# A change to a kernel

A Trainium2 kernel in Tile. Each change is traced through the code before it is run; then its result is given, and at the end why.

## The inputs

From the reference program:

~~~python
D_MODEL = 1024
BATCH = 1
SEQ = 512
DEPTH = 2
HEAD_DIM = 64
MIX_WIDTH = D_MODEL
ATT_Q_HEADS = (MIX_WIDTH // 2) // HEAD_DIM
ATT_KV_HEADS = 2
ATT_GROUP = ATT_Q_HEADS // ATT_KV_HEADS
ATT_WIDTH = ATT_Q_HEADS * HEAD_DIM
ATT_KV_WIDTH = ATT_KV_HEADS * HEAD_DIM
WINDOW = 128
BLOCK = 128
RWKV_HEADS = (MIX_WIDTH // 4) // HEAD_DIM
RWKV_WIDTH = RWKV_HEADS * HEAD_DIM
DECAY_LORA = 64
ICLR_LORA = 64
GATE_LORA = 128
RWKV_GN_EPS = 64e-5
CONV_WIDTH = MIX_WIDTH - ATT_WIDTH - RWKV_WIDTH
CONV_K = 3
ATT_PROJ_WIDTH = ATT_WIDTH + 2 * ATT_KV_WIDTH
RWKV_SIZES = (RWKV_WIDTH, RWKV_WIDTH, RWKV_WIDTH, DECAY_LORA, ICLR_LORA, GATE_LORA)
RWKV_PROJ_WIDTH = 3 * RWKV_WIDTH + DECAY_LORA + ICLR_LORA + GATE_LORA
CONV_PROJ_WIDTH = 3 * CONV_WIDTH
PROJ_WIDTH = ATT_PROJ_WIDTH + RWKV_PROJ_WIDTH + CONV_PROJ_WIDTH
D_FF = 2816
N_MOD = 9
EPS = 1e-6
kernel_name = "hymba_style_hybrid_swa_rwkv7_shortconv_macaron_adaln"
_drawn_inputs = setup_inputs
def setup_inputs(seed: int = 0) -> dict:
    key = jax.random.key(seed)
    ks = iter(jax.random.split(key, 32))
    nrm = lambda shape, s: jax.random.normal(next(ks), shape, jnp.float32) * s
    L, D = DEPTH, D_MODEL
    return {
        'x': nrm((BATCH, SEQ, D), 1.0),
        'c': nrm((BATCH, D), 1.0),
        'w_ada': nrm((L, D, N_MOD * D), 0.1 * D ** -0.5),
        'b_ada': nrm((L, N_MOD * D), 0.01),
        'g_ffn1': 1.0 + nrm((L, D), 0.05),
        'w_ffn1_in': nrm((L, D, 2 * D_FF), D ** -0.5),
        'w_ffn1_out': nrm((L, D_FF, D), D_FF ** -0.5),
        'g_mix': 1.0 + nrm((L, D), 0.05),
        'w_mix_in': nrm((L, D, PROJ_WIDTH), D ** -0.5),
        'w_mix_out': nrm((L, MIX_WIDTH, D), MIX_WIDTH ** -0.5),
        'att_q_gain': 1.0 + nrm((L, HEAD_DIM), 0.05),
        'att_k_gain': 1.0 + nrm((L, HEAD_DIM), 0.05),
        'att_sinks': nrm((L, ATT_Q_HEADS), 1.0),
        'rwkv_mu': jax.random.uniform(next(ks), (L, RWKV_PROJ_WIDTH), jnp.float32),
        'rwkv_w0': jax.random.uniform(next(ks), (L, RWKV_WIDTH), jnp.float32, -6.0, -1.0),
        'rwkv_w_w2': nrm((L, DECAY_LORA, RWKV_WIDTH), 0.1 * DECAY_LORA ** -0.5),
        'rwkv_a0': nrm((L, RWKV_WIDTH), 0.1),
        'rwkv_a_w2': nrm((L, ICLR_LORA, RWKV_WIDTH), 0.1 * ICLR_LORA ** -0.5),
        'rwkv_g_w2': nrm((L, GATE_LORA, RWKV_WIDTH), GATE_LORA ** -0.5),
        'rwkv_k_k': 1.0 + nrm((L, RWKV_WIDTH), 0.1),
        'rwkv_k_a': 1.0 + nrm((L, RWKV_WIDTH), 0.1),
        'rwkv_r_k': nrm((L, RWKV_HEADS, HEAD_DIM), 0.1),
        'rwkv_gn_w': 1.0 + nrm((L, RWKV_WIDTH), 0.05),
        'rwkv_gn_b': nrm((L, RWKV_WIDTH), 0.01),
        'conv_w': nrm((L, CONV_K, CONV_WIDTH), CONV_K ** -0.5),
        'g_ffn2': 1.0 + nrm((L, D), 0.05),
        'w_ffn2_in': nrm((L, D, 2 * D_FF), D ** -0.5),
        'w_ffn2_out': nrm((L, D_FF, D), D_FF ** -0.5),
    }
def setup_inputs(seed=0):
    import zlib
    import numpy as np
    out = dict(_drawn_inputs(seed))
    spreads = {}
    factors = {'att_q_gain': 6.777,
     'att_k_gain': 7.327,
     'att_sinks': 12.419,
     'rwkv_w_w2': 8.0,
     'rwkv_a0': 3.526,
     'rwkv_a_w2': 3.645,
     'rwkv_gn_w': 3.338,
     'rwkv_gn_b': 8.0}
    for name, (base, spread) in spreads.items():
        noise = np.random.default_rng([zlib.crc32(name.encode()), seed]).standard_normal(out[name].shape)
        drawn = base * np.exp(spread * noise) if base else spread * noise
        out[name] = __import__('jax').numpy.asarray(drawn.astype(out[name].dtype))
    for name, factor in factors.items():
        out[name] = (out[name] * factor).astype(out[name].dtype)
    return out
~~~

## The kernel

This version passes the check below. Parts that the changes do not touch are left out, as marked.

~~~python
import math
from contextlib import nullcontext
import concourse.bass as bass
import concourse.tile as tile
from concourse import mybir
from concourse._compat import with_exitstack
F32 = mybir.dt.float32
F32R = mybir.dt.float32r
I32 = mybir.dt.int32
AF = mybir.ActivationFunctionType
ALU = mybir.AluOpType
AXL = mybir.AxisListType
ORDER = mybir.DependencyInfo(mybir.DependencyClass.NoSync, mybir.DependencyReason.DATA)
SYNC = mybir.DependencyInfo(mybir.DependencyClass.Sync, mybir.DependencyReason.DATA)
P = 128
D = 1024
T = 512
L = 2
KD = D // P
FF = 2816
NF = FF // P
EPS = 1e-6
GN_EPS = 64e-5
NB = T // P
CH = 64
NC = T // CH
HB = math.exp(-0.5) / 2
BASE = 16
PAD = 24
GROUPS = ((0, 12), (12, 22))
STEP = 0.65
PACE = {"rwkv": 1.1, "att": 1.0, "LT": 1.0}
LOG = False
def _columns(spec):
    cols, n = {}, 0
    for name, w in spec:
        cols[name] = (n, n + w)
        n += w
    return cols, n
PAR, NPAR = _columns((
# ... lines 41 to 44 left out
CON, NCON = _columns((
# ... lines 46 to 49 left out
def trunk_kernel(ctx, tc, ins, out, layers=L, phases=("ffn1", "mix", "ffn2")):
    nc = tc.nc
    PSUM = bass.MemoryType.PSUM
    const = ctx.enter_context(tc.tile_pool(name="const", bufs=1))
    small_ = ctx.enter_context(tc.tile_pool(name="small", bufs=2))
    hp_ = ctx.enter_context(tc.tile_pool(name="hres", bufs=1))
    wp = ctx.enter_context(tc.tile_pool(name="wp", bufs=3))
    hnp = [ctx.enter_context(tc.tile_pool(name=n, bufs=KD)) for n in ("hnp", "hnp2")]
    sp = ctx.enter_context(tc.tile_pool(name="sp", bufs=2))
    ps = ctx.enter_context(tc.tile_pool(name="ps", bufs=4, space=PSUM))
    dram = ctx.enter_context(tc.tile_pool(name="dram", bufs=1, space=bass.MemoryType.DRAM))
    tt, stt, ts = nc.vector.tensor_tensor, nc.vector.scalar_tensor_tensor, nc.vector.tensor_scalar
    act, mm = nc.scalar.activation, nc.tensor.matmul
    def E(name="e", dt=F32):
        return sp.tile([P, T], dt, name=name, tag="e", bufs=4)
    BANKS = ("mm", "r0", "r1", "x")
    turn = [0]
    def psum(shape, name, tag="x"):
        return ps.tile(shape, F32, name=name, tag=tag, bufs=2)
    def psmm(tags=("mm",)):
        turn[0] += 1
        return psum([P, T], "ps_mm", tags[turn[0] % len(tags)])
    def weave(x):
        return x.rearrange("p (b a) -> p a b", b=2)
    def paired(acc):
        return acc.rearrange("p (a b) -> p a b", b=2)
    def inorder(x, parts=1):
        return x.rearrange("p (h b a) -> p h b a", h=parts, b=2) if parts > 1 else x.rearrange("p (b a) -> p b a", b=2)
    class Woven:
        def __init__(self, pt, parts=1):
            self.parts = parts
            how = ("p (h a b) -> p h b a", {"h": parts}) if parts > 1 else ("p (a b) -> p b a", {})
            self.view = pt.rearrange(how[0], b=2, **how[1])
        def like(self, x):
            return inorder(x, self.parts)
        def pieces(self, x):
            return [(self.view, self.like(x))] if self.parts == 1 else [(self.view[:, h], self.like(x)[:, h]) for h in range(self.parts)]
    def mm3(acc, w, k, x, sl, start, stop):
        wH, wL, xH, xL = w[0][:, k], w[1][:, k], weave(x[0][:, sl]), weave(x[1][:, sl])
        acc = paired(acc)
        mm(acc, wH, xH, start=start, stop=False)
        mm(acc, wH, xL, start=False, stop=False)
        latest["large"] = mm(acc, wL, xH, start=False, stop=stop)
    latest = {}
    def queue_behind(name):
        return tc.issue_after(latest[name].ins) if name in latest else nullcontext()
    def split(hi, lo, src, behind=None):
        a, d = behind or (None, None)
        with queue_behind(a):
            nc.scalar.copy(hi, src)
        with queue_behind(d):
            return nc.vector.tensor_sub(lo, src, hi.bitcast(F32))
    ALL = slice(0, T)
    HALVES = (slice(0, T // 2), slice(T // 2, T))
    rows = (slice(0, CH), slice(CH, P))
    cT = const.tile([P, KD], F32, name="cT")
    nc.sync.dma_start(cT, ins["cT"])
    con = const.tile([P, NCON], F32, name="con")
    nc.sync.dma_start(con[:, :P], ins["con"][:, :P])
    h = []
    for i in range(KD):
        t = hp_.tile([P, T], F32, name=f"h{i}")
        nc.sync.dma_start(t, ins["xT"][i])
        h.append(t)
    par = const.tile([P, L, NPAR], F32, name="par")
    nc.sync.dma_start(par, ins["par"])
    const.tile([P, PAD], F32, name="pad")
    cact = const.tile([P, KD], F32, name="cact")
    act(cact, cT, AF.Silu)
    ones_f = sp.tile([P, P], F32, name="ones_f", tag="e", bufs=4)
    nc.vector.memset(ones_f, 1.0)
    ones_r = const.tile([P, P], F32R, name="ones_r")
# ... lines 122 to 125 left out
    for name, v in (("eps", EPS), ("eps64", 64 * EPS), ("gneps", GN_EPS), ("nhb", -HB)):
        t = const.tile([P, 1], F32, name=f"v_{name}")
        nc.vector.memset(t, v)
        vals[name] = t
    def prm(l, name):
        a, b = PAR[name]
        return par[:, l, a:b]
    def cst(name):
        a, b = CON[name]
        return con[:, a:b]
    def rep(name, n):
        a = cst(name)
        return a.unsqueeze(1).to_broadcast([P, n, a.shape[1]])
    def rep2(name, n):
        a = cst(name)
        return a.unsqueeze(1).unsqueeze(1).to_broadcast([P, 2, n, a.shape[1]])
    mod = {}
    ada_turn = [0]
    todo = [(l, i, k) for l in range(layers) for i in range(9) for k in range(KD)][2 * KD :]
    def ada_dot(out_, w, crep):
        stt(w, w, 1.0, crep, ALU.mult, ALU.mult, accum_out=out_)
    def ada_crep(pool):
        c = pool.tile([P, D], F32, name="crep", tag="crep", bufs=1)
        nc.sync.dma_start(c, ins["crep"])
        act(c, c, AF.Silu)
        return c
    def ada_steps(pool, crep, n, behind=None):
        cols = []
        for l, i, k in todo[:n]:
            ada_turn[0] += 1
            w = pool.tile([P, D], F32, name="wada", tag=("first", "third", "sum1")[ada_turn[0] % 3], bufs=1)
            nc.gpsimd.dma_start(w, ins["wadaT"][l, i, k])
            cols.append(w)
        with tc.issue_after(behind.ins) if behind else nullcontext():
            for m, (w, (l, i, k)) in enumerate(zip(cols, todo)):
                if (l, i) not in mod:
                    mod[l, i] = const.tile([P, KD], F32, name=f"mod{l}_{i}")
                ada_dot(mod[l, i][:, k : k + 1], w, crep)
                k0 = k if m == 0 or k == 0 else k0
                if k == KD - 1 or m == len(todo[:n]) - 1:
                    v = mod[l, i][:, k0 : k + 1]
                    tt(v, v, prm(l, "b_ada")[:, i * KD + k0 : i * KD + k + 1], ALU.add)
        del todo[:n]
    def ada_until(pool, crep, l, i):
        while todo and todo[0] <= (l, i, KD - 1):
            ada_steps(pool, crep, 1)
    def new_ss():
        return sp.tile([P, T], F32, name="ss", tag="ss")
    def add_ss(ss, i, sl=ALL):
        if ss is None:
            return
        if i == 0:
            act(ss[:, sl], h[0][:, sl], AF.Square)
        else:
            sq = square(i, sl)
            latest["dve"] = tt(ss[:, sl], ss[:, sl], sq, ALU.add)
    def square(i, sl):
        sq = E("sq")[:, sl]
        latest["act"] = act(sq, h[i][:, sl], AF.Square)
        return sq
    def norm(l, g, ish, isc, ss):
        hn = [tuple(hnp[k // 4].tile([P, T], F32R, name=n, tag="hn") for n in ("hnH", "hnL")) for k in range(KD)]
        gm = small_.tile([P, KD], F32, name="gmod", tag="gmod")
        rstd = {}
        def scale(ks=slice(0, KD)):
            stt(gm[:, ks], mod[l, isc][:, ks], 1.0, prm(l, g)[:, ks], ALU.add, ALU.mult)
        def stats(sl, sqs):
            pt = psum([P, 2], "ps_ss")
            for b in range(2):
                cols = slice(b * P, (b + 1) * P)
                parts = [ss[:, sl][:, cols]] + [sq[:, cols] for sq in sqs]
                for n, x in enumerate(parts):
                    mm(pt[:, b : b + 1], x, ones[:, :1], start=n == 0, stop=n == len(parts) - 1)
            r = E("rstd")[:, :2]
            latest["act"] = act(r, pt, AF.Sqrt, bias=vals["eps"], scale=1.0 / D)
            latest["dve"] = nc.vector.reciprocal(r, r)
            rstd[sl.start] = r
        def spread(sl):
            r, pt = rstd[sl.start], psum([P, T // 2], "ps_rstd", "r0" if sl.start else "x")
            for b in range(2):
                mm(pt[:, b * P : (b + 1) * P], r[:, b : b + 1].to_broadcast([P, P]), cst("ident"), start=True, stop=True, is_transpose=True)
            rstd[sl.start] = pt
        def apply(sl, ks=range(KD)):
            for i in ks:
                a, b, sh = hn[i][0][:, sl], hn[i][1][:, sl], mod[l, ish][:, i : i + 1]
                t = E("hn_t")[:, : T // 2]
                stt(t, h[i][:, sl], gm[:, i : i + 1], rstd[sl.start], ALU.mult, ALU.mult)
                latest["act"] = latest["norm_act"] = act(a, t, AF.Identity, bias=sh)
                latest["dve"] = latest["norm_dve"] = stt(b, t, sh, a.bitcast(F32), ALU.add, ALU.subtract)
        return hn, scale, stats, spread, apply
    loads = []
    def load_w(src, n=KD, raw=None, pair=None, behind=None):
        w = raw or wp.tile([P, KD, P], F32, name="wraw", tag="wraw", bufs=2)
        wH, wL = pair or (wp.tile([P, KD, P], F32R, name=x, tag=x, bufs=4) for x in ("wH", "wL"))
        loads.append(nc.sync.dma_start(w[:, :n], src))
        split(wH[:, :n], wL[:, :n], w[:, :n], behind)
        return wH, wL
    def projector(srcs, hn, tags, pts=None, ahead=0, ready=(), first=("mm", "mm", "r1")):
        ws = list(ready)
        def fetch(n):
            places = {3: ("norm_act", "norm_dve"), 4: ("act", "dve")} if ready else {}
            ws.extend(load_w(s, behind=places.get(len(ws))) for s in srcs[len(ws) : n])
# ... lines 228 to 242 left out
        for n in range(n0, len(srcs)):
# ... lines 244 to 249 left out
            yield Woven(pt)
    def residual(pt, i, gate, ss, sl=ALL):
        hs = inorder(h[i][:, sl])
        done = stt(hs, Woven(pt).view, gate[:, i : i + 1], hs, ALU.mult, ALU.add)
        add_ss(ss, i, sl)
        return done
    def last_residual(pt, i, gate, ss, sl):
        residual(pt, i, gate, None, sl)
        return None if ss is None else square(i, sl)
    def ffn(l, w_in, w_pair, w_out, hn, im, ss, need, then, first, ready, coming):
        H2 = T // 2
        lo_, hi_ = HALVES
        with tc.tile_pool(name="act", bufs=1) as ap_:
            com = {n: tuple(ap_.tile([P, 4, H2], F32R, name=x, tag="com", bufs=8) for x in ("comH", "comL")) for n in ("P1", "P2", "T3", "T4")}
            n_first = 2 if first is None else 4
            tiles = (t for t in projector([w_in[l, j, g] for j in range(2 * n_first) for g in range(2)], hn, BANKS[:3], first, 1, ready) if t is not None)
            xs, waiting, done, after, second = {}, [], [None], [None], [None]
            def flush():
                for f in waiting:
                    done[0] = f()
                waiting.clear()
            def hl(w, add_to=None):
                pair = tuple(wp.tile([P, KD, P], F32R, name=x, tag=x, bufs=4) for x in ("wH", "wL"))
                parted = split(*pair, w)
                if add_to is not None:
                    with tc.issue_after(parted.ins):
                        tt(add_to, add_to, w, ALU.add)
                return pair
            def raw(src, tag=None):
                w = (ap_.tile if tag else wp.tile)([P, KD, P], F32, name=tag or "wraw", tag=tag or "wraw", bufs=1 if tag else 2)
                with tc.issue_after(after[0].ins) if after[0] else nullcontext():
                    nc.sync.dma_start(w, src)
                return w
            def plus(w, src):
                nc.gpsimd.dma_start(w, src, accum_op=ALU.add)
            def new_x(p):
                X = tuple(ap_.tile([P, 2, T], F32R, name=x, tag="act", bufs=12) for x in ("actH", "actL"))
                for i in range(2):
                    xs[2 * p + i] = tuple(x[:, i] for x in X)
                return X
            rows_, sums = [], {}
            def whole(n):
                for k in (2 * n, 2 * n + 4):
                    x = ap_.tile([P, 2, T], F32, name="x", tag="act", bufs=12)
                    for i in range(2):
                        tt(x[:, i], *(t.bitcast(F32) for t in hn[k + i]), ALU.add)
                    rows_.append(x)
            def combine(name):
# ... lines 298 to 300 left out
                q = sums["P2"] if name == "T4" else ap_.tile([P, 4, H2], F32, name="q", tag=tags[name], bufs=1)
# ... lines 302 to 315 left out
            def prod(pt, w, x, start):
                for i in range(2):
                    acc = paired(pt[:, i])
                    for k in range(4):
                        wH, wL = (t[:, 4 * i + k] for t in w)
                        xH, xL = weave(x[k][0]), weave(x[k][1])
                        mm(acc, wH, xH, start=start and i + k == 0, stop=False, skip_group_check=True)
                        mm(acc, wH, xL, start=False, stop=False, skip_group_check=True)
                        mm(acc, wL, xH, start=False, stop=k == 3, skip_group_check=True)
            def put(X, sl, x):
                nc.scalar.copy(X[0][:, :, sl], x)
                return tt(X[1][:, :, sl], x, X[0][:, :, sl].bitcast(F32), ALU.subtract)
            def pair_in(p):
                A = lambda g, kh: w_pair[l, p, g, kh]
                turns = ("r0", "r1") if p % 2 else ("r1", "r0")
                pD, pF, pG = (psum([P, 2, H2], n, t) for n, t in zip(("ps_d", "ps_f", "ps_g"), ("mm",) + turns))
                vD, vF, vG = (t.rearrange("p i (a b) -> p i b a", b=2) for t in (pD, pF, pG))
                flat = lambda t: t.rearrange("p i (b a) -> p i b a", b=2)
                X = new_x(p)
                half_ = lambda n: E(n).rearrange("p (i t) -> p i t", i=2)
                S = raw(A(1, 0), ("sum0", "sum1")[p % 2])
                plus(S, A(1, 1))
                with tc.issue_after(second[0].ins) if second[0] else nullcontext():
                    first_sum = hl(S)
                prod(pF, first_sum, P1, True)
                up = half_("up")
                nc.scalar.copy(flat(up), vF)
                a11 = raw(A(0, 0), "first")
                prod(pD, hl(a11, S), B11, True)
                s1 = half_("s1")
                copied = nc.scalar.copy(flat(s1), vD)
                flush()
                prod(pD, hl(S), P2, False)
                s2 = half_("s2")
                second[0] = nc.scalar.copy(flat(s2), vD)
                a12 = raw(A(0, 1))
                prod(pG, hl(a12, S), B21, True)
                gate = half_("gate")
                tt(flat(gate), vG, flat(s1), ALU.add)
                act(gate, gate, AF.Silu)
                S3 = raw(A(0, 0), "third")
                plus(S3, A(1, 0))
                prod(pD, hl(S3), T3, False)
                tt(flat(up), vD, flat(up), ALU.add)
                with tc.issue_after(copied.ins):
                    last = hl(S)
                prod(pF, last, B22, False)
                tt(flat(s2), vF, flat(s2), ALU.add)
                act(s2, s2, AF.Silu)
                tt(up, s2, up, ALU.mult)
                put(X, hi_, up)
                def rest():
                    prod(pD, hl(raw(A(1, 1))), T4, False)
                    tt(flat(gate), vD, flat(gate), ALU.mult)
                    return put(X, lo_, gate)
                waiting.append(rest)
            turn_ = [0]
            def pieces(i, g, j0, j1):
                n = (j1 - j0) // 2
                for k0 in (j0, j0 + n):
                    turn_[0] += 1
                    w = None
                    if g and (turn_[0] - 2 * KD - 1) % 6 > 1:
                        w = ap_.tile([P, KD, P], F32, name="wraw", tag="com", bufs=8)
                    elif not g and i < 7 and turn_[0] % 3 == 0:
                        w = ap_.tile([P, KD, P], F32, name="wraw", tag="sum0", bufs=1)
                    yield k0, n, load_w(w_out[l, i, :, k0 : k0 + n], n, w)
            when = {8 * (n_first == 4) + m: n for m, n in ((1, 0), (3, 1), (4, "P1"), (5, "P2"), (6, "T3"), (7, "T4"))}
            beside = lambda m: m in when and (combine if type(when[m]) is str else whole)(when[m])
            crep = ada_crep(ap_) if n_first == 4 else None
            for g, (j0, j1) in enumerate(GROUPS):
                for p in range(j0 // 2, j1 // 2):
                    if p < n_first:
                        X = new_x(p)
                        for j in (2 * p, 2 * p + 1):
# ... lines 391 to 393 left out
                            s = E("silu")
                            act(pg.like(s), pg.view, AF.Silu)
                            for seen, part in pu.pieces(s):
                                stt(part, part, -1.0, seen, ALU.mult, ALU.mult)
                            nc.scalar.copy(xs[j][0], s)
                            behind = tt(xs[j][1], s, xs[j][0].bitcast(F32), ALU.subtract)
                            beside(2 * j + 1)
                            if n_first == 4:
                                ada_steps(ap_, crep, (0, 0, 4, 4, 0, 3, 0, 0)[j], behind)
                    else:
                        after[0] = None if g or p > n_first + 1 else loads[-2]
                        pair_in(p)
                        after[0] = None
                flush()
                if g and ss is not None:
                    act(E("none")[:, :1], xs[j1 - 1][0][:, :1].bitcast(F32), AF.Sqrt, bias=vals["eps"], scale=0.0)
                if todo and not crep:
                    with tc.issue_after(loads[-1].ins):
                        crep = ada_crep(ap_)
                if g == 0:
                    cg = small_.tile([P, KD], F32, name="cg", tag="cg")
                    if n_first == 4:
                        ada_until(ap_, crep, l, im + 2)
                k1 = 0
                for i in range(KD - 2 * g):
                    if i < 7 - g:
                        many = 3 if not g else (2, 3, 3, 3, 3, 2)[i] if n_first == 4 else (3, 3, 3, 2, 2, 2)[i]
                        ada_steps(ap_, crep, many, done[0])
                    if g == 0:
                        k0, k1 = k1, KD if not todo or todo[0] > (l, im + 2, KD) else todo[0][2]
                        if k1 > k0:
                            ts(cg[:, k0:k1], mod[l, im + 2][:, k0:k1], -0.5, -0.5, ALU.mult, ALU.add)
                    pt = psmm(BANKS[:3])
                    for k0_, n, w in pieces(i, g, j0, j1):
                        for k in range(n):
                            mm3(pt, w, k, xs[k0_ + k], ALL, k0_ + k == j0, k0_ + k == j1 - 1)
                    done[0] = residual(pt, i, cg, ss if g else None)
            n = (j1 - j0) // 2
            last = {}
            for i in (6, 7):
                for j in (j0, j0 + n):
                    pair = tuple(ap_.tile([P, KD, P], F32R, name=x, tag="com", bufs=8) for x in ("wH", "wL"))
                    last[i, j] = load_w(w_out[l, i, :, j : j + n], n, None, pair)
            raws, nxt = [], []
            for w, t in zip(coming, ("first", "third", "sum1")):
                raws.append(ap_.tile([P, KD, P], F32, name="wraw", tag=t, bufs=1))
                loads.append(nc.sync.dma_start(raws[-1], w))
            def next_weights(n):
                for w in raws[len(nxt) : n]:
                    nxt.append(tuple(wp.tile([P, KD, P], F32R, name=x, tag=x, bufs=4) for x in ("wH", "wL")))
                    split(*nxt[-1], w, ("act", "dve"))
            ada_until(ap_, crep, *need)
            stats, spread, apply = then()
            sqs = []
# ... lines 448 to 469 left out
    def mix(l, hn, ss, mp, then, ready):
        wi, wo1, wo2 = ins["wmi"], ins["wmo1"], ins["wmo2"]
        def small(name, w, bufs=2):
            return mp.tile([P, w], F32, name=name, tag=name, bufs=bufs)
        def pair(name):
            pool = hnp[name in ("y4", "y5", "yr")]
            return tuple(pool.tile([P, T], F32R, name=name + n, tag="hn") for n in "HL")
        def S(q, name, shape=(P, T)):
            return mp.tile(list(shape), F32, name=f"{name}{q}", tag=f"s{q}", bufs=8)
        def U(q, name, shape):
            return mp.tile(shape, F32, name=f"{name}{q}", tag=f"u{q}", bufs=4)
        def EQ(q, name):
            return mp.tile([P, T], F32, name=name, tag=f"e{q}", bufs=2)
        def EA(name):
            return mp.tile([P, T], F32, name=name, tag="ea", bufs=3)
        def A(name):
            return mp.tile([P, T], F32, name=name, tag="att", bufs=2)
        def headsum(src, name, tag="x"):
            pt = psum([P, T], name, tag)
            mm(pt, cst("bones"), src, start=True, stop=True)
            return pt
        chunks = lambda t: t.rearrange("p (c t) -> p c t", t=CH)
        blocks = lambda t: t.rearrange("p (b c) -> p b c", c=P)
        lw = mp.tile([P, 2 * P], F32, name="lw", tag="lw")
        nc.sync.dma_start(lw, ins["lora"][l])
        mu, cwp = prm(l, "mu"), prm(l, "cw")
        cm = small_.tile([P, KD], F32, name="cm", tag="cg")
        ts(cm, mod[l, 5], 1.0, None, ALU.add)
        done = set()
        k_, r_, v_, yr = {}, {}, {}, {}
        got = {}
        def shifted(pt, j, z):
            act(pt.like(z), pt.view, AF.Copy, scale=got["om"][:, j : j + 1])
            w = T // (2 * pt.parts)
            for b in range(2 * pt.parts):
                later = z[:, b * w + 1 : min(b * w + w + 1, T)]
                seen = pt.view[:, b] if pt.parts == 1 else pt.view[:, b // 2, b % 2]
                stt(later, seen[:, : later.shape[1]], mu[:, j : j + 1], later, ALU.mult, ALU.add)
            return z
        lead = [None]
        def pe(*args, **kw):
            m = mm(*args, **kw)
            if lead[0] is not None:
                tc.add_manual_dep(m.ins, lead[0].ins.name, ORDER, reason="a step stands behind the large products before it")
                lead[0] = None
            return m
        def turn_(pt, x):
            for b in range(NB):
                pe(pt[:, b], x[:, b * P : (b + 1) * P], cst("ident"), start=True, stop=True, is_transpose=True)
# ... lines 519 to 535 left out
        def spread_heads(r, pts):
            for i, pt in enumerate(pts):
                for b in range(NB):
                    pe(pt[:, b * P : (b + 1) * P], r[:, i, b].rearrange("p g z -> p (g z)"), cst("ident"), start=True, stop=True, is_transpose=True)
            return pts
        def products():
            tiles = projector([wi[l, n] for n in range(20)], hn, ("mm",), ahead=1, ready=ready, first=("mm", "r1", "r1"))
            def tile_():
                pt = None
                while pt is None:
                    pt = next(tiles)
                    if pt is None:
                        yield
                return pt
            def large():
                lead[0] = latest["large"]
# ... lines 552 to 578 left out
            V = blocks(A("V"))
            nc.scalar.copy(V, pv)
            qr = mp.tile([P, 4, T], F32, name="qr", tag="qr")
# ... lines 582 to 622 left out
            gd = shifted((yield from tile_()), 7, mp.tile([P, T], F32, name="gd", tag="gd"))
# ... lines 624 to 627 left out
            for q in range(2):
# ... lines 629 to 634 left out
                cv = mp.tile([P, T], F32, name="conv_y", tag="cv", bufs=1) if q == 0 else EA("conv_y")
# ... lines 636 to 639 left out
                tt(pt.like(cv), pt.view, pt.like(cv), ALU.mult)
                yc.append(cv)
            xs = [pair(f"y{k}") for k in range(6)]
            for k in (4, 5):
                split(*xs[k], yc[k - 4])
            done.add("in")
            begun = [(load_w(wo1[l, i, :, :6], 6), psmm()) for i in range(2)]
            for i in range(2):
                for k in (4, 5):
                    mm3(begun[i][1], begun[i][0], k, xs[k], ALL, k == 4, False)
                    yield
            while "ya" not in done:
                yield "stuck"
            for k in range(4):
                split(*xs[k], qr[:, k])
            got["xs"] = xs
            ws = [w for w, _ in begun]
            for i in range(KD - 2):
                if i:
                    ws.append(load_w(wo1[l, i + 1, :, :6], 6) if i + 1 < KD - 2 else load_w(wo1[l, 6]))
                w, pt = ws[i], begun[i][1] if i < 2 else psmm()
                for k in (4, 5, 0, 1, 2, 3)[2 * (i < 2) :]:
                    mm3(pt, w, k, xs[k], ALL, k == 4, k == 3)
                    yield
                residual(pt, i, cm, None)
            last = [(6, ws[6], psmm()), (7, load_w(wo1[l, 7]), psmm())]
            got["last"] = last
            for i, w, pt in last:
# ... lines 668 to 671 left out
        def inverse():
            LT = got["LT"]
            NM = CH // BASE
            square = lambda t: t[:, : BASE * BASE].rearrange("p (t u) -> p t u", u=BASE)
            G, V_ = square(EQ(0, "G")), square(EQ(1, "inv"))
            NE, PM = 2 * NB, BASE * (CH + 1)
            PE_ = 2 * NM * PM
            dl = dram.tile([2 * NE * PE_], F32, name="dl", tag="dl", bufs=2)
            for q in range(2):
                own = dl[q * NE * PE_ : (q + 1) * NE * PE_].rearrange("(n x) -> n x", x=PE_)
                for c in range(2):
                    part = own[:, c * NM * PM :][:, : CH * CH].rearrange("n (p j) -> p n j", j=CH)
                    nc.gpsimd.dma_start(part, LT[q][rows[c]].rearrange("p e b t -> p (e b) t"))
            corner = dl.rearrange("(g y) -> g y", y=PM)[:, : BASE * CH].rearrange("g (r j) -> g r j", j=CH)
            nc.gpsimd.dma_start(G, corner[:, :, :BASE])
            nc.gpsimd.memset(V_, 0.0)
            nc.gpsimd.memset(V_.rearrange("p t u -> p (t u)")[:, :: BASE + 1], 1.0)
            yield 0, 12.0
            for s in range(BASE - 1):
                n = BASE - 1 - s
                t = mp.tile([P, BASE * BASE // 4], F32, name="elim", tag="elim", bufs=2)[:, : n * (s + 1)].rearrange("p (t u) -> p t u", u=s + 1)
# ... lines 693 to 696 left out
            C = EQ(0, "C").rearrange("p (q n u) -> p q n u", q=4, u=BASE)
            di = dram.tile([2 * NE, 2 * NM * BASE, BASE], F32, name="di", tag="di", bufs=2)
            nc.gpsimd.dma_start(di.rearrange("n (m t) u -> (n m) t u", t=BASE), V_)
            nc.gpsimd.dma_start(C[:, :2].rearrange("p q n u -> p (q n) u"), di.rearrange("n p u -> p n u"))
            C_ = [C[:, q] for q in range(2)]
            yield 0, 12.5
            T_, TT = ([S(q, n, (P, 2, NB, CH)) for q in range(2)] for n in ("T", "TT"))
# ... lines 704 to 711 left out
        def rwkv():
            lo, omka = got["lo"], got["omka"]
            cw = [slice(q * P, (q + 1) * P) for q in range(2)]
            R = ("r0", "r1")
# ... lines 716 to 718 left out
            def both():
                turn[0] ^= 1
                return (0, 1) if turn[0] else (1, 0)
            def banks(name):
                return [psum([P, T], name, R[q]) for q in range(2)]
            def sums(src, name, qs, tags=R):
                pt = [psum([P, T], name, t) for t in tags]
                for q in qs:
                    pe(pt[q], cst("bones"), src[q], start=True, stop=True)
                return pt
# ... lines 729 to 756 left out
            AR = [U(q, "AR", [P, 2, NC, CH]) for q in range(2)]
# ... lines 758 to 769 left out
            B_, K_ = ([U(q, n, [P, 2, NB, 2, CH]) for q in range(2)] for n in "BK")
# ... lines 771 to 785 left out
            def quarters(name, n=1, w=CH):
                return [[psum([P, n, NB, w], name, R[q]) for _ in range(2)] for q in range(2)]
            def gathered(pts, j):
                return [(slice(0, P), 0, pts[0][:, j])] + [(rows[c], 1, pts[1][rows[1 - c], j]) for c in range(2)]
            def invert():
                T_, TT = got["T"], got["TT"]
                X = [S(q, "X", (P, 2, NB, CH)) for q in range(2)]
                def each(q, pts, j, lhs, rhs):
                    for b, e, c in corners:
                        pe(pts[q][e][rows[c ^ e], j, b], lhs[q][rows[c], e, b], rhs[q][rows[c], e, b], start=True, stop=True)
# ... lines 796 to 816 left out
            LT = [B[:, :, :, 0] for B in B_]
# ... lines 818 to 824 left out
            AX = [U(q, "AX", [P, 2, NB, 2, CH]) for q in range(2)]
# ... lines 826 to 877 left out
            TT = got["TT"]
# ... lines 879 to 889 left out
            GT, N, RT = ([chunks(S(q, n)) for q in range(2)] for n in ("GT", "N", "RT"))
# ... lines 891 to 900 left out
            for q in qs:
                for c, pg in enumerate(pts[q]):
                    tt(GT[q][:, c::2], pg[:, 0], rep("i64", NB), ALU.add)
                    tt(N[q][:, c::2], pg[:, 1], pc[q][:, c::2].unsqueeze(2).to_broadcast([P, NB, CH]), ALU.mult)
# ... lines 905 to 918 left out
            for q in qs:
                for c, po in enumerate(pts[q]):
                    tt(RT[q][:, c::2], po[:, 0], AR[q][:, 1, c::2], ALU.add)
                    nc.scalar.copy(chunks(y[q])[:, c::2], po[:, 1])
            yield 3.0, 1.2
            for c in range(1, NC - 1):
                qs = both()
                pt = [psum([P, CH], "ps_s", R[q]) for q in range(2)]
# ... lines 927 to 943 left out
            gw = mp.tile([P, 2 * P], F32, name="gw", tag="lw")
            nc.sync.dma_start(gw, ins["gw2"][l])
            act(small("root", 1), sq[qs[1]][:, :1], AF.Sqrt, bias=vals["eps"], scale=0.0)
            yield 1.8, 3.2
# ... lines 948 to 961 left out
        def attention():
            kt, V, qr, rq = got["kt"], got["V"], got["qr"], got["rq"]
            snk = prm(l, "sinks").rearrange("p (i g) -> p g i", g=2)
            def scores(b):
                qs = slice(b * P, (b + 1) * P)
                both = [mp.tile([P, 4, P], F32, name="Sc", tag="Sc", bufs=2) for _ in range(2)]
# ... lines 968 to 1001 left out
            def together(m, other, kind=ORDER):
                if other is not None:
                    tc.add_manual_dep(m.ins, other.ins.name, kind, reason="both groups run together")
            def turned(b, Sc):
                pt = psum([P, 4, P], "ps_pt")
                for i in range(4):
                    pe(pt[:, i], Sc[:, i], cst("ident"), start=True, stop=True, is_transpose=True)
                both = []
                for name, src in (("mc", b), ("mp", b - 1))[: 1 + (b > 0)]:
                    t = E("p" + name)
                    made[0] = tt(t.rearrange("p (i q) -> p i q", q=P), pt, rep(name, 4), ALU.mult)
                    both.append((t, src))
                return both
# ... lines 1015 to 1039 left out
        while more or live:
            for n in [n for n in waiting if n in done]:
                live[n], ready_[n] = waiting.pop(n)(), clock
            n = min(live, key=ready_.get, default=None)
# ... lines 1044 to 1075 left out
        for i, w, pt in got["last"]:
# ... lines 1077 to 1080 left out
        for i, w, _ in got["last"]:
# ... lines 1082 to 1095 left out
    def normed(n, ss):
        l, p = seq[n]
        g, im = what[p]
        return norm(l, g, im, im + 1, ss)
    def begin(pool):
        hn = [tuple(hnp[k // 4].tile([P, T], F32R, name=n, tag="hn") for n in ("hnH", "hnL")) for k in range(KD)]
        g1 = prm(0, "g1")
        bsh, bsc = (prm(0, "b_ada")[:, i * KD : (i + 1) * KD] for i in range(2))
        col = {n: pool.tile([P, KD], F32, name=n, tag=n) for n in ("sc", "sh", "gb", "gm0", "sh0")}
        stt(col["gb"], bsc, 1.0, g1, ALU.add, ALU.mult)
        wa, wf, ws = {}, [], []
        def fetch(m):
            for n in (0, 2):
                w = pool.tile([P, 2, D], F32, name="wada", tag="wada", bufs=8)
                nc.sync.dma_start(w, ins["wa0"][m, :, n : n + 2])
                wa[m, n], wa[m, n + 1] = w[:, 0], w[:, 1]
        def fetch_w():
            j, g = divmod(len(wf), 2)
            w = pool.tile([P, KD, P], F32, name="wfirst", tag="wfirst", bufs=4)
            nc.sync.dma_start(w, ins["w1i"][0, j, g])
            wf.append(w)
        def split_w(n):
            pair = tuple(wp.tile([P, KD, P], F32R, name=x, tag=x, bufs=4) for x in ("wH", "wL"))
            split(*pair, wf[n])
            ws.append(pair)
        def scales(m):
            for n in range(2):
                k = slice(2 * m + n, 2 * m + n + 1)
                ada_dot(col["sc"][:, k], wa[m, n], crep)
                stt(col["gm0"][:, k], col["sc"][:, k], g1[:, k], col["gb"][:, k], ALU.mult, ALU.add)
        def shifts(m):
            k0, k1 = (slice(2 * m + n, 2 * m + n + 1) for n in range(2))
            ada_dot(col["sh"][:, k0], wa[m, 2], crep)
            tt(col["sh0"][:, k0], col["sh"][:, k0], bsh[:, k0], ALU.add)
            pt = psum([P, 1], "ps_ada")
            for k in range(KD):
                mm(pt, wa[m, 3][:, k * P : (k + 1) * P], cact[:, k : k + 1], start=k == 0, stop=k == KD - 1)
            tt(col["sh0"][:, k1], pt, bsh[:, k1], ALU.add)
        def normed(k):
            z = E("z")
            tt(z, h[k], rstd, ALU.mult)
            x = E("hn_t")
            act(x, z, AF.Identity, bias=col["sh0"][:, k : k + 1], scale=col["gm0"][:, k : k + 1])
            split(*hn[k], x)
        pw = psum([P, T], "ps_warm", "r1")
        wide = ones_r.unsqueeze(1).to_broadcast([P, 4, P])
        def warm(n):
            for _ in range(n):
                mm(pw.rearrange("p (a b) -> p a b", b=P), ones_r, wide, start=True, stop=True)
        warm(3)
        crep = pool.tile([P, D], F32, name="crep", tag="crep")
        for hf in range(2):
            pt = psum([P, 4, P], "ps_crep")
            for k in range(4):
                mm(pt[:, k], cT[:, 4 * hf + k : 4 * hf + k + 1].to_broadcast([P, P]), cst("ident"), start=True, stop=True)
            act(crep[:, hf * 512 : hf * 512 + 512], pt.rearrange("p k n -> p (k n)"), AF.Silu)
        fetch(0)
        fetch_w()
        fetch_w()
        fetch(1)
# ... lines 1156 to 1158 left out
        fetch(3)
        nc.sync.dma_start(con[:, P:], ins["con"][:, P:])
        warm(20)
        ss = new_ss()
        for i in range(KD):
            add_ss(ss, i)
        pt = psum([P, NB], "ps_ss")
# ... lines 1166 to 1168 left out
        r = pool.tile([P, NB], F32, name="rstd_t", tag="rstd_t")
        act(r, pt, AF.Sqrt, bias=vals["eps"], scale=1.0 / D)
# ... lines 1171 to 1183 left out
        for m in range(4):
# ... lines 1185 to 1187 left out
            elif m == 3:
                groups = [(n, 6 + k) for n in range(4) for k in range(2)]
            for g, (n, k) in enumerate(groups):
                mm3(pts[n], ws[n], k, hn[k], ALL, k == 0, k == KD - 1)
                if m < 3 and g == 1:
# ... lines 1193 to 1200 left out
    with tc.tile_pool(name="first", bufs=1) as fp:
        hn, first = begin(fp)
    ready = ()
    for n, (l, p) in enumerate(seq):
        im = what[p][1]
        coming = ()
        if n + 1 < len(seq):
            l1, p1 = seq[n + 1]
            coming = [ins["wmi"][l1, t] if p1 == "mix" else ins[p1.replace("ffn", "w") + "i"][l1, t // 2, t % 2] for t in range(3)]
        nss = new_ss() if n + 1 < len(seq) else None
        nxt = []
        def then():
            if nss is None:
                return [lambda *_: None] * 3
            nhn, scale, *steps = normed(n + 1, nss)
            nxt.append(nhn)
            scale()
            return steps
        if p == "mix":
            with tc.tile_pool(name="mix", bufs=1) as mp:
                ready = mix(l, hn, nss, mp, then, ready) or ()
        else:
            w, need = ("w1", (l, 7)) if p == "ffn1" else ("w2", (l + 1, 1))
            ready = ffn(l, ins[w + "i"], ins[w + "p"], ins[w + "o"], hn, im, nss, need, then, first, ready, coming)
        first = None
        hn = nxt[0] if nxt else None
    for i in range(KD):
        nc.sync.dma_start(out[i], h[i])
def lay_out(i):
    import numpy as np
    a = {}
    c = np.ascontiguousarray
    a["xT"] = c(i["x"][0].T).reshape(KD, P, T)
    a["cT"] = c(i["c"].reshape(KD, P).T)
    wT = i["w_ada"].reshape(L, D, 9, KD, P).transpose(0, 2, 3, 4, 1)
    a["wadaT"] = c(wT)
    last = i["w_ada"][0, :, :D].reshape(KD, P, 4, 2, P)[:, :, :, 1].transpose(2, 1, 0, 3).reshape(4, P, D)
    a["wa0"] = c(np.stack([wT[0, 1, ::2], wT[0, 1, 1::2], wT[0, 0, ::2], last], axis=2))
    a["crep"] = c(np.broadcast_to(i["c"].reshape(1, D), (P, D)))
    for n, w in (("w1", "w_ffn1_in"), ("w2", "w_ffn2_in")):
        a[n + "i"] = c(i[w].reshape(L, KD, P, 2, NF, P)[:, :, :, :, :8].transpose(0, 4, 3, 2, 1, 5))
        wp = i[w].reshape(L, 2, 4, P, 2, NF // 2, 2, P).transpose(0, 5, 4, 1, 3, 6, 2, 7)
        a[n + "p"] = c(wp.reshape(L, NF // 2, 2, 2, P, KD, P))
    for n, w in (("w1o", "w_ffn1_out"), ("w2o", "w_ffn2_out")):
        a[n] = c(i[w].reshape(L, NF, P, KD, P).transpose(0, 3, 2, 1, 4))
    pairs = np.concatenate([np.r_[g * CH : (g + 1) * CH] for t in range(4) for g in (t, 4 + t)])
    rw = lambda j: np.r_[768 + j * P : 768 + (j + 1) * P]
    cv = lambda j: np.r_[1792 + j * P : 1792 + (j + 1) * P]
    order = [rw(j) for j in (6, 2, 3)] + [np.r_[512:768], pairs] + [rw(j) for j in (0, 1, 4, 5, 7)]
    order += [cv(j) for j in (2, 4, 0, 3, 5, 1)]
    wm = i["w_mix_in"][:, :, np.concatenate(order)]
    a["wmi"] = c(wm.reshape(L, KD, P, 20, P).transpose(0, 3, 2, 1, 4))
    wo = i["w_mix_out"]
    w1 = wo[:, np.concatenate([pairs, np.r_[768:1024], np.r_[512:768]])]
    a["wmo1"] = c(w1.reshape(L, KD, P, KD, P).transpose(0, 3, 2, 1, 4))
    w2 = wo[:, 512:768, : 6 * P].reshape(L, 2, P, 2, 3, P)
    a["wmo2"] = c(w2.transpose(0, 3, 2, 4, 1, 5).reshape(L, 2, P, 6, P))
    a["lora"] = c(np.concatenate([i["rwkv_w_w2"], i["rwkv_a_w2"]], axis=1))
    a["gw2"] = c(i["rwkv_g_w2"])
    def cols(v, n):
        return v.reshape(L, n, P).transpose(2, 0, 1)
    def twice(v):
        return np.concatenate([v, v], axis=1).T[:, :, None]
    sinks = i["att_sinks"][:, [0, 4, 1, 5, 2, 6, 3, 7]]
    a["par"] = c(np.concatenate([
        cols(i["b_ada"], 72), cols(i["g_ffn1"], 8), cols(i["g_mix"], 8), cols(i["g_ffn2"], 8),
        twice(i["att_q_gain"]), twice(i["att_k_gain"]), np.broadcast_to(sinks[None], (P, L, 8)),
        cols(i["rwkv_mu"], 8), cols(i["rwkv_w0"], 2), cols(i["rwkv_a0"], 2), cols(i["rwkv_k_k"], 2),
        cols(i["rwkv_k_a"], 2), cols(i["rwkv_r_k"].reshape(L, 256), 2), cols(i["rwkv_gn_w"], 2),
        cols(i["rwkv_gn_b"], 2), cols(i["conv_w"].reshape(L, 768), 6),
    ], axis=2))
    r, s = np.arange(P)[:, None], np.arange(P)[None, :]
    u, v = r % CH, np.arange(CH)[None, :]
    def lower(k, u, v):
        return (u >> (k + 1) == v >> (k + 1)) & ((u >> k) & 1 == 1) & ((v >> k) & 1 == 0)
    con = [r == s, r // CH == s // CH, r // CH == np.arange(32)[None, :], (r == s) - (r // CH == s // CH) / CH, u < v, u <= v]
    con += [u // BASE == v // BASE, lower(4, u, v), lower(5, u, v)]
    con += [u == v, r <= s, r > s, s <= r]
    a["con"] = c(np.concatenate([np.asarray(x, np.float32) for x in con], axis=1))
    return a
def kernel(**inputs):
    import numpy as np
    import concourse.bacc as bacc
    from concourse.bass_utils import run_bass_kernel_spmd
    arrays = {"in_" + k: v for k, v in lay_out({k: np.asarray(v) for k, v in inputs.items()}).items()}
    nc = bacc.Bacc("TRN2", target_bir_lowering=False, num_devices=1)
    ins = {k[3:]: nc.dram_tensor(k, v.shape, mybir.dt.from_np(v.dtype), kind="ExternalInput").ap() for k, v in arrays.items()}
    out = nc.dram_tensor("out", (KD, P, T), F32, kind="ExternalOutput").ap()
    with tile.TileContext(nc) as tc:
        trunk_kernel(tc, ins, out)
    res = run_bass_kernel_spmd(nc, [arrays], core_ids=[0])
    return np.ascontiguousarray(res.results[0]["out"].reshape(D, T).T)[None]
~~~

## The check

Each version is built for the chip and then run in the instruction-level simulator with its race detector on. The run must end, and the outputs must be finite and agree with the reference within bounds. A version can fail by a data race, a semaphore race, a deadlock, NaN or inf, wrong values, a read of memory that it has not written, or a refusal by the build. The simulator fills memory that was never written with NaN and refuses most reads of bytes that still belong to an earlier tile. Tile gives a tile its slot at its first write; tiles of one tag take their slots in the order in which the code first writes them, while other ready work may be reordered; a deadlock over slots is found when the kernel is built.

## Change 1, to the kernel above

~~~diff
--- before.py
+++ after.py
@@ -144,28 +144,30 @@
     todo = [(l, i, k) for l in range(layers) for i in range(9) for k in range(KD)][2 * KD :]
     def ada_dot(out_, w, crep):
         stt(w, w, 1.0, crep, ALU.mult, ALU.mult, accum_out=out_)
+    silu_c = dram.tile([P, D], F32, name="silu_c", tag="silu_c")
     def ada_crep(pool):
         c = pool.tile([P, D], F32, name="crep", tag="crep", bufs=1)
-        nc.sync.dma_start(c, ins["crep"])
-        act(c, c, AF.Silu)
+        nc.sync.dma_start(c, silu_c)
         return c
-    def ada_steps(pool, crep, n, behind=None):
-        cols = []
-        for l, i, k in todo[:n]:
-            ada_turn[0] += 1
-            w = pool.tile([P, D], F32, name="wada", tag=("first", "third", "sum1")[ada_turn[0] % 3], bufs=1)
-            nc.gpsimd.dma_start(w, ins["wadaT"][l, i, k])
-            cols.append(w)
+    def ada_load(w):
+        nc.gpsimd.dma_start(w, ins["wadaT"][todo[0]])
+        return w, todo.pop(0)
+    def ada_sums(cols, crep, behind=None):
         with tc.issue_after(behind.ins) if behind else nullcontext():
-            for m, (w, (l, i, k)) in enumerate(zip(cols, todo)):
+            for m, (w, (l, i, k)) in enumerate(cols):
                 if (l, i) not in mod:
                     mod[l, i] = const.tile([P, KD], F32, name=f"mod{l}_{i}")
                 ada_dot(mod[l, i][:, k : k + 1], w, crep)
                 k0 = k if m == 0 or k == 0 else k0
-                if k == KD - 1 or m == len(todo[:n]) - 1:
+                if k == KD - 1 or m == len(cols) - 1:
                     v = mod[l, i][:, k0 : k + 1]
                     tt(v, v, prm(l, "b_ada")[:, i * KD + k0 : i * KD + k + 1], ALU.add)
-        del todo[:n]
+    def ada_steps(pool, crep, n, behind=None):
+        cols = []
+        for _ in todo[:n]:
+            ada_turn[0] += 1
+            cols.append(ada_load(pool.tile([P, D], F32, name="wada", tag=("first", "third", "sum1")[ada_turn[0] % 3], bufs=1)))
+        ada_sums(cols, crep, behind)
     def ada_until(pool, crep, l, i):
         while todo and todo[0] <= (l, i, KD - 1):
             ada_steps(pool, crep, 1)
@@ -399,7 +401,7 @@
                             behind = tt(xs[j][1], s, xs[j][0].bitcast(F32), ALU.subtract)
                             beside(2 * j + 1)
                             if n_first == 4:
-                                ada_steps(ap_, crep, (0, 0, 4, 4, 0, 3, 0, 0)[j], behind)
+                                ada_steps(ap_, crep, (0, 0, 4, 4, 0, 0, 0, 0)[j], behind)
                     else:
                         after[0] = None if g or p > n_first + 1 else loads[-2]
                         pair_in(p)
@@ -417,7 +419,7 @@
                 k1 = 0
                 for i in range(KD - 2 * g):
                     if i < 7 - g:
-                        many = 3 if not g else (2, 3, 3, 3, 3, 2)[i] if n_first == 4 else (3, 3, 3, 2, 2, 2)[i]
+                        many = 3 * (i < 6) if not g else (2, 3, 3, 3, 3, 2)[i] if n_first == 4 else (3, 3, 3, 2, 2, 2)[i]
                         ada_steps(ap_, crep, many, done[0])
                     if g == 0:
                         k0, k1 = k1, KD if not todo or todo[0] > (l, im + 2, KD) else todo[0][2]
@@ -661,7 +663,16 @@
                 for k in (4, 5, 0, 1, 2, 3)[2 * (i < 2) :]:
                     mm3(pt, w, k, xs[k], ALL, k == 4, k == 3)
                     yield
-                residual(pt, i, cm, None)
+                added = residual(pt, i, cm, None)
+                if i == 1:
+                    assert "o" in done
+                    crep = mp.tile([P, 2, D], F32, name="crep", tag="qr")[:, 0]
+                    nc.gpsimd.dma_start(crep, silu_c)
+                if i in (1, 4):
+                    cols = [ada_load(U(1, "wada", [P, D])) for _ in range(4 if i == 1 else 2)]
+                if i > 2:
+                    ada_sums(cols[:2], crep, added)
+                    del cols[:2]
             last = [(6, ws[6], psmm()), (7, load_w(wo1[l, 7]), psmm())]
             got["last"] = last
             for i, w, pt in last:
@@ -920,6 +931,7 @@
                 for c, po in enumerate(pts[q]):
                     tt(RT[q][:, c::2], po[:, 0], AR[q][:, 1, c::2], ALU.add)
                     nc.scalar.copy(chunks(y[q])[:, c::2], po[:, 1])
+            done.add("o")
             yield 3.0, 1.2
             for c in range(1, NC - 1):
                 qs = both()
@@ -1149,6 +1161,7 @@
             for k in range(4):
                 mm(pt[:, k], cT[:, 4 * hf + k : 4 * hf + k + 1].to_broadcast([P, P]), cst("ident"), start=True, stop=True)
             act(crep[:, hf * 512 : hf * 512 + 512], pt.rearrange("p k n -> p (k n)"), AF.Silu)
+        nc.gpsimd.dma_start(silu_c, crep)
         fetch(0)
         fetch_w()
         fetch_w()
@@ -1220,7 +1233,7 @@
             with tc.tile_pool(name="mix", bufs=1) as mp:
                 ready = mix(l, hn, nss, mp, then, ready) or ()
         else:
-            w, need = ("w1", (l, 7)) if p == "ffn1" else ("w2", (l + 1, 1))
+            w, need = ("w1", (l, 6)) if p == "ffn1" else ("w2", (l + 1, 1))
             ready = ffn(l, ins[w + "i"], ins[w + "p"], ins[w + "o"], hn, im, nss, need, then, first, ready, coming)
         first = None
         hn = nxt[0] if nxt else None
@@ -1236,7 +1249,6 @@
     a["wadaT"] = c(wT)
     last = i["w_ada"][0, :, :D].reshape(KD, P, 4, 2, P)[:, :, :, 1].transpose(2, 1, 0, 3).reshape(4, P, D)
     a["wa0"] = c(np.stack([wT[0, 1, ::2], wT[0, 1, 1::2], wT[0, 0, ::2], last], axis=2))
-    a["crep"] = c(np.broadcast_to(i["c"].reshape(1, D), (P, D)))
     for n, w in (("w1", "w_ffn1_in"), ("w2", "w_ffn2_in")):
         a[n + "i"] = c(i[w].reshape(L, KD, P, 2, NF, P)[:, :, :, :, :8].transpose(0, 4, 3, 2, 1, 5))
         wp = i[w].reshape(L, 2, 4, P, 2, NF // 2, 2, P).transpose(0, 5, 4, 1, 3, 6, 2, 7)
~~~

### Trace

1. Hunks in order.
 - ada helpers: new DRAM tile `silu_c` [128,1024]. `ada_crep` loads it by sync DMA with no activation. `ada_steps` is cut into `ada_load` (DMA, then pop of `todo`) and `ada_sums` (dots and bias).
 - `n_first == 4` list: the entry at j=5 goes from 3 to 0.
 - Group 0 `many`: 3 becomes `3 * (i < 6)`.
 - `products`: `added`, an assert on "o", `crep` in tag "qr", `wada` tiles in tag "u1", sums for i > 2.
 - `rwkv`: `done.add("o")` after the RT and y writes.
 - `begin`: gpsimd DMA from `crep` into `silu_c`.
 - `need` for ffn1: (l,7) becomes (l,6).
 - `lay_out`: the "crep" input is removed.

2. Who writes `silu_c` before its first read? `begin` runs before any `ffn`. There `act(crep[:, hf * 512 : hf * 512 + 512], pt..., AF.Silu)` fills both halves, and `nc.gpsimd.dma_start(silu_c, crep)` copies [128,1024] to [128,1024]. In the matmul, `cT[:, col]` broadcast is the stationary operand and the identity the moving one, so out[m,n] = cT[n,col]. Column 128·col+n therefore holds silu(c) at that index on every partition, as the old broadcast input did after Silu. Producer and consumers share a tracked tile, so the sync-queue read waits for the gpsimd-queue write. The removed `ins["crep"]` has no other printed reader. No fault here.

3. Does the new load index correctly? `ins["wadaT"][todo[0]]` indexes with the tuple (l,i,k), and the array has shape (2,9,8,128,1024), so the slice is [128,1024]. `return w, todo.pop(0)` pops the same entry whose weights were loaded. `for _ in todo[:n]` walks a copy, so the pops are harmless. From this point an entry has left `todo` once it is loaded; only the list `cols` still remembers that its dot is owed.

4. Counts for layer 0 ffn1. `todo` starts at (0,2,0).
 - j=2 and j=3 take 4 each: 8, so i=2 is complete.
 - Group 0: 3 for each i=0..5, which is 18, and 0 at i=6. Running total 26.
 - Group 1: 2+3+3+3+3+2 = 16. Running total 42.
 - Entries (0,2..6) are 40, so 42 ends with (0,7,0) and (0,7,1) done. `need` (0,6) adds nothing.
 - `todo[0]` is (0,7,2), and six columns of `mod[0,7]`, k=2..7, are left to the mix phase.

 The gate is safe: `todo[0]` = (0,3,0) or later exceeds (0,2,8), so `cg` is filled whole at i=0.

5. Later counts, if the mix phase takes six entries. Layer 0 ffn2 starts at (0,8,0). After three, six and nine entries, k1 is 3, 6 and 8, which keeps ahead of the `cg` column in use. It takes 18+15 = 33, ending at (1,3,1), past `need` (1,1). Layer 1 ffn1 takes 33 more, ending at (1,7,2); again six are left. Layer 1 ffn2 has eight, taken as 3, 3 and 2. The split 4 + 2 in `products` matches the six.

6. Slots of the mix tiles. `crep` [P,2,D] is 2048 fp32 per partition, equal to `qr` [P,4,T]. The printed last read of `qr` in `products` is `split(*xs[k], qr[:, k])`, ahead of the new tile, and attention is past "ya". Only half 0 is written, and only half 0 is read. `U(1, "wada", [P, D])` is 1024 fp32; AR, B, K and AX of u1 are 2·8·64 or 2·4·2·64 = 1024 each, so the slot does not grow. The printed last AR read is the RT addition just above `done.add("o")`. Lines 905 to 918 are left out, and whether "o" is always set by i=1 depends on the unseen interleaver; the assert would stop the build if not. No finding rests on it.

7. Do the sums in `products` consume every loaded column? The loop runs i=0..5; here by hand for layer 0.
 - i=0: neither condition holds.
 - i=1: `cols = [ada_load(U(1, "wada", [P, D])) for _ in range(4 if i == 1 else 2)]` loads k=2,3,4,5. `todo[0]` becomes (0,7,6).
 - i=2: nothing, since `i > 2` is false.
 - i=3: `ada_sums(cols[:2], crep, added)` does k=2,3 and the bias over 2:4; `del cols[:2]` leaves k=4,5.
 - i=4: the same `cols = [...]` runs first, with range 2. It assigns and does not append, so the list holding k=4,5 is replaced by k=6,7. Then the sums do k=6,7 and the deletion leaves the list empty.
 - i=5: `cols[:2]` is empty, and `ada_sums` does nothing.

 Columns 4 and 5 of `mod[0,7]` are loaded, popped from `todo`, and never summed.

8. Can another line fill them? In the `mod` tiles `ada_dot` writes only the column of an entry in `cols`, and the bias addition covers k0..k: here 2:4 and 6:8, earlier 0:2 within ffn1. The two popped entries can no longer be reached by `ada_steps` or `ada_until`. Nothing printed clears the tile: `mod[l, i] = const.tile([P, KD], ...)` has no memset. The remaining lines of mix are partly left out, but no printed line gives them a route to these entries.

9. Are those columns read? The next phase after mix is ffn2, whose norm uses im=6 as shift and im+1=7 as scale. `then()` calls `scale()`, which with its default slice runs `stt(gm[:, ks], mod[l, isc][:, ks], 1.0, ...)` over all eight columns of `mod[0,7]`. The tile already counts as written through its other columns, so nothing blocks the read. It belongs to the const pool under its own name and that pool stays open, so no earlier tile owned those bytes; the simulator's fill there is NaN. `gm[:, 4:6]` becomes NaN, `apply` multiplies `h[4]` and `h[5]` by it, and the contractions over all eight k spread NaN through ffn2 to the residual and the output. Layer 1 repeats the loss.

10. Remaining places. `added` is the vector instruction returned by `residual`, so `issue_after` receives a valid one. The two unused wada tiles have a write and no reader, which leaves no read for their slots to wait on. The DMA operands are SBUF and DRAM only, which the Trainium skill's DMA page allows. The slices of the bias range use valid columns.

11. Weighing. The dropped pair k=4,5 is certain on every schedule, because it is Python list handling at trace time. The assert on "o" is only possible, with its deciding lines unseen. A read of unwritten bytes is the cause, but these bytes carry the NaN fill, so the fault should first show as NaN in the ffn2 norm of layer 0. The forecast is NaN, with a report of an unwritten read as the nearest alternative.

Verdict before the run: it produces NaN or inf (chance of passing: 3 in 100).

### Result

The version read memory that it had not written, or went out of bounds.

~~~text
RuntimeError: Attempt to read data for sbuf tensor mod0_7_3363 (id: 466) accessed memory that's partially uninitialized
~~~

## Trying a fix

Step 7 found this fault, with steps 8 and 9: the tile `mod0_7` in the message is `mod[0,7]`, partly unwritten because columns 4 and 5 never get sums. The `cols` assignment at i=4 is the line at fault; the list has to keep its two pending entries.

~~~diff
--- before.py
+++ after.py
@@ -670,5 +670,5 @@
                     nc.gpsimd.dma_start(crep, silu_c)
                 if i in (1, 4):
-                    cols = [ada_load(U(1, "wada", [P, D])) for _ in range(4 if i == 1 else 2)]
+                    cols = (cols if i == 4 else []) + [ada_load(U(1, "wada", [P, D])) for _ in range(4 if i == 1 else 2)]
                 if i > 2:
                     ada_sums(cols[:2], crep, added)
~~~

The sums now take columns 2 and 3 at i=3, 4 and 5 at i=4, and 6 and 7 at i=5, in both layers, so `scale()` reads a full tile. The two late loads need slots of tag `u1`; four exist, and the sums at i=3 release two before them. The remaining risk is a later `u1` tile or `qr` reader in left-out lines, or a slot deadlock; the assert on "o" limits it. Chance of passing: 88 in 100.

The patched version passed the check.

The patched version passes in the simulator (not run on a chip). This confirms that the loaded columns are summed before they are read, and that the late loads and the left-out lines bring no refusal or deadlock. The patch cures the fault and gives up nothing of the change. It sits at the only printed place that drops a list of owed sums.

## Why change 1 failed

The rule comes from the message: a read such as the one in `scale()` that takes in unwritten bytes is refused even where other bytes of the tile are written. Before the change `ada_steps` loaded its entries, summed them and only then ran `del todo[:n]`, all in one call, so no entry could leave `todo` with its sum still owed.

On a chip (not run) the failing code leaves those columns holding whatever SBUF held before, so the scale for k=4 and 5 would be wrong; harm, not only an objection.

The trace in hindsight. The cause was right, but the forecast named the wrong kind of failure: NaN, where the run was refused at the read. Step 7 decided the cause by running i=0 to 5 by hand.

Step 9 is false: "The tile already counts as written through its other columns, so nothing blocks the read". The message refuses a read that is "partially uninitialized". Step 11 is false with it: "the fault should first show as NaN"; the refused read comes first.

Step 5's "ending at (1,3,1)" and "ending at (1,7,2)" hold for the entry that then stands first in `todo`. The last entries taken are (1,3,0), after eight of layer 0 and 25 of layer 1, and (1,7,1), so six are left, k=2 to 7, as the step says. The other recounts hold: 8+18+16 = 42 entries, eight in layer 1 ffn2, 1024 elements per u1 tile.

Step 6 left the assert on "o" open, on unseen lines; the error is from running the program, so the build got past it, and it did so again in the patched version.

To carry over. When work is split so that entries are loaded in one loop trip and consumed in later ones, run the list by hand across every trip and check that a second load appends to what is still owed. Check too whether the reader takes the whole tile, since here one unwritten part of it was enough for refusal.
